# A change to a kernel

A Trainium2 kernel in raw Bass. Each change is traced through the code before it is run; then its result is given, and at the end why.

## The inputs

From the reference program:

~~~python
D_MODEL = 1024
BATCH = 1
SEQ = 256
DEPTH = 2
DEC_BATCH = 1
DEC_SEQ = 512
PAST_LEN = 128
GRID_W = 64
N_MIXERS = 2
N_RET_LAYERS = (DEPTH + 1) // 2
N_NA_LAYERS = DEPTH // 2
RET_HEADS = 4
RET_QK_DIM = D_MODEL // RET_HEADS
RET_V_DIM = 2 * D_MODEL // RET_HEADS
RET_CHUNK = 128
ROPE_THETA = 10000.0
NA_HEADS = 16
NA_HEAD_DIM = D_MODEL // NA_HEADS
NA_MAX_ROWS = 8
NA_WIN_COLS = 16
NA_Q_COLS = 16
NA_BAND_COLS = 32
N_EXPERTS = 16
EC_CAPACITY = 2
D_FF_EXPERT = D_MODEL
PLE_DIM = 256
NORM_EPS = 1e-6
kernel_name = "hybrid_retention_natten_ec_encoder"
F32 = jnp.float32
_drawn_inputs = setup_inputs
def setup_inputs(seed: int = 0) -> dict:
    key = jax.random.key(seed)
    ks = jax.random.split(key, 24)
    def nrm(k, shape, scale):
        return jax.random.normal(k, shape, F32) * scale
    def gain(k, shape):
        return 1.0 + 0.05 * jax.random.normal(k, shape, F32)
    D = D_MODEL
    base_logit = jnp.asarray(np.log(2.0 ** (5 + np.arange(RET_HEADS)) - 1.0), F32)
    return {
        "x_prompt": nrm(ks[0], (BATCH, SEQ, D), 1.0),
        "x_sample": nrm(ks[1], (DEC_BATCH, DEC_SEQ, D), 1.0),
        "p_prompt": nrm(ks[2], (DEPTH, BATCH, SEQ, PLE_DIM), 1.0),
        "p_sample": nrm(ks[3], (DEPTH, DEC_BATCH, DEC_SEQ, PLE_DIM), 1.0),
        "ret_w_in": nrm(ks[4], (N_RET_LAYERS, D, 6 * D), D ** -0.5),
        "ret_decay_logit": base_logit[None, None, :] + nrm(ks[5], (N_RET_LAYERS, 2, RET_HEADS), 0.1),
        "ret_gn_w": gain(ks[6], (N_RET_LAYERS, 2 * D)),
        "ret_w_out": nrm(ks[7], (N_RET_LAYERS, 2 * D, D), (2 * D) ** -0.5),
        "na_w_in": nrm(ks[8], (N_NA_LAYERS, D, 3 * D), D ** -0.5),
        "na_rpb": nrm(ks[9], (N_NA_LAYERS, NA_HEADS, 2 * NA_MAX_ROWS - 1, 2 * NA_WIN_COLS - 1), 0.1),
        "na_w_out": nrm(ks[10], (N_NA_LAYERS, D, D), D ** -0.5),
        "mix_norm": gain(ks[11], (DEPTH, D)),
        "ffn_norm": gain(ks[12], (DEPTH, D)),
        "ple_norm": gain(ks[13], (DEPTH, D)),
        "router_w": nrm(ks[14], (DEPTH, D, N_EXPERTS), D ** -0.5),
        "exp_w_gate": nrm(ks[15], (DEPTH, N_EXPERTS, D, D_FF_EXPERT), D ** -0.5),
        "exp_w_up": nrm(ks[16], (DEPTH, N_EXPERTS, D, D_FF_EXPERT), D ** -0.5),
        "exp_w_down": nrm(ks[17], (DEPTH, N_EXPERTS, D_FF_EXPERT, D), D_FF_EXPERT ** -0.5),
        "ple_w_up": nrm(ks[18], (DEPTH, PLE_DIM, D), PLE_DIM ** -0.5),
        "ple_w_gate": nrm(ks[19], (DEPTH, D, D), D ** -0.5),
        "final_norm": gain(ks[20], (D,)),
    }
def setup_inputs(seed=0):
    import zlib
    import numpy as np
    out = dict(_drawn_inputs(seed))
    spreads = {}
    factors = {'na_rpb': 3.38, 'ple_norm': 3.877}
    for name, (base, spread) in spreads.items():
        noise = np.random.default_rng([zlib.crc32(name.encode()), seed]).standard_normal(out[name].shape)
        drawn = base * np.exp(spread * noise) if base else spread * noise
        out[name] = __import__('jax').numpy.asarray(drawn.astype(out[name].dtype))
    for name, factor in factors.items():
        out[name] = (out[name] * factor).astype(out[name].dtype)
    return out
~~~

## The kernel

This version passes the check below. Parts that the changes do not touch are left out, as marked.

~~~python
from contextlib import ExitStack
import numpy as np
import concourse.bass as bass
from concourse import mybir
ALU = mybir.AluOpType
ACT = mybir.ActivationFunctionType
AX_X = mybir.AxisListType.X
F32 = mybir.dt.float32
F32R = mybir.dt.float32r
BF16 = mybir.dt.bfloat16
U32 = mybir.dt.uint32
P = 128
D = 1024
DT = D // P
SEQ_P, SEQ_S = 256, 512
TOK = SEQ_P + SEQ_S
TT = TOK // P
GROUPS = [(0, SEQ_P), (SEQ_P, SEQ_S)]
HALF = 512
EPS = 1e-6
RET_HEADS, RET_DK, RET_DV = 4, 256, 512
UNITS = [(0, 0), (0, 1), (1, 0), (1, 1), (2, 0), (2, 1), (3, 1), (3, 0)]
# ... lines 23 to 50 left out
class Plan:
# ... lines 52 to 54 left out
    def add(self, phase, keys, passes=1):
        places = [place for _, place in keys]
        local = {}
        for key, place in keys:
            local[place] = local.get(place, 0) + 1
            per = places.count(place) if passes > 1 else 0
            self.where[phase, key] = (place, self.count[place] + local[place], per)
        for place, n in local.items():
            self.count[place] += n * passes
    def get(self, phase, key, i):
        place, first, per = self.where[phase, key]
        return place, first, per, at(first, per, i)
# ... lines 67 to 80 left out
def chunk_count(phase, c, i=0):
    return {"first": c + 1, "moe": at(c + 9, 12, i), "last": 12 * (EXPERTS - 1) + c - 3,
            "down": 12 * EXPERTS + c - 11}[phase]
def used_count(phase, c, i=0):
# ... lines 85 to 87 left out
def psum_keys(keys):
    return [(k, n % 8) for n, k in enumerate(keys)]
# ... lines 90 to 96 left out
def ret_keys():
    keys = norm_keys(0, (0, 1)) + [("qk", 0, f) for f in range(4)]
    for u in range(len(UNITS)):
# ... lines 100 to 105 left out
        keys += [("lg", 1), ("o", u, 0), ("lt", 1), ("o", u, 1), ("aff", 1)] if u == LAST else [("o", u, t) for t in range(nt)]
        keys += [("tr", u, t) for t in range(nt - 1)]
        keys += [("qk", u + 1, f) for f in range(4)] if u < LAST else []
        keys += [("tr", u, nt - 1)]
# ... lines 110 to 117 stand in the diff
        if k[:3] == "out":
            keys.append(("out", int(k[3]), int(k[4])))
        elif k[:4] == "norm":
            keys += norm_keys(4, (int(k[4]),))
# ... lines 122 to 128 left out
        seq += [("qk0", u + 1), ("qk1", u + 1)] if u < LAST else []
        seq += [("o0", u), ("o1", u)]
    return seq
RET_CHUNKS = ret_chunks()
# ... lines 133 to 149 stand in the diff
                out.append((phase, chunk, k, before))
    return out
def na_step(u, more):
# ... lines 153 to 163 stand in the diff
    for u in range(NA_STEPS):
        score, trans, out, _, dense, _ = na_step(u, more)
        if score:
            keys.append(("s", u))
# ... lines 168 to 171 left out
        if dense and dense[1][0] == 0:
            keys.append(dense[0])
# ... lines 174 to 176 left out
    for k in keys:
        kind = k[0] if k[0] in place else "dense"
        n = seen.get(kind, 0)
        seen[kind] = n + 1
        banks = place.get(kind, [6, 7])
        out.append((k, banks[n % len(banks)]))
    return out
def build(nc, x_prompt, x_sample, p_prompt, p_sample, ret_w_in, ret_decay_logit, ret_gn_w, ret_w_out,
# ... lines 185 to 188 left out
    with ctx:
# ... lines 190 to 205 left out
        xt = [put(f"xt{k}", [P, DT, TOK], 96 + 24 * k, F32R) for k in range(2)]
        w_parts = [put(f"w_parts{k}", [P, 2, 2048], kb, F32R) for k, kb in enumerate((96, 112, 128, 160))]
        resid = put("resid", [P, TT, D], 144)
        xn = put("xn", [P, 2, D], 168)
        xn_first = [put(f"xn_first{t}", [P, D], kb) for t, kb in enumerate((64, 68, 72, 76, 60, 84))]
        xn_mid = [put(f"xn_mid{t}", [P, D], kb) for t, kb in enumerate((176, 180, 60, 84, 168, 192))]
        xn_late = [put(f"xn_late{t}", [P, D], kb) for t, kb in enumerate((168, 172, 66, 70, 74, 78))]
# ... lines 213 to 230 left out
        r_og = [put(f"r_og{t}", [P, 512], kb) for t, kb in enumerate((184, 186, 192, 194))]
        r_gn = put("r_gn", [P, 2 * D], 168)
        m_x = put("m_x", [CAP, D], 144)
        m_silu = put("m_silu", [CAP, 2, HALF], 148)
# ... lines 235 to 239 left out
        m_at = [[put(f"m_at{l}{g}", [EXPERTS, GROUPS[g][1]], kb + 2 - 2 * g) for g in range(2)]
                for l, kb in enumerate((188, 196))]
        m_lg = [put(f"m_lg{l}", [P, TT, EXPERTS], kb) for l, kb in enumerate((191, 199))]
        e_w = [put(f"e_w{c}", [P, 2, 2048], kb, F32R) for c, kb in enumerate((16, 74, 176, 16, 32))]
# ... lines 244 to 246 left out
        e_sig = put("e_sig", [P, 2, HALF], 90)
        n_qk = [put(f"n_qk{k}", [P, 4, TOK], kb, F32R) for k, kb in enumerate((48, 188))]
# ... lines 249 to 254 left out
        n_w = [put(f"n_w{f}", [P, 2, 2048], kb, F32R) for f, kb in enumerate((48, 176))]
# ... lines 256 to 279 left out
        bank = [ctx.enter_context(nc.psum_tensor(f"bank{b}", [P, HALF], F32)) for b in range(8)]
# ... lines 281 to 283 left out
        def plan_moe(l):
            psum.add(f"route{l}", ([((k, t, c), (2 * t + c) % 4) for k, t, c in norm_keys(1, (0, 1))] if l == 0 else []) +
                     [(("lg", 0), 4), (("lt", 0), 5), (("aff", 0), 4), ("gate", 6), ("idx", 7)])
            psum.add(f"rows{l}", moe_x)
            psum.add(f"first{l}", moe_gu + moe_x)
            psum.add(f"moe{l}", moe_gu + moe_h + moe_x + moe_y, EXPERTS - 2)
            psum.add(f"last{l}", moe_gu + moe_h + moe_y)
            psum.add(f"down{l}", [("h0", 4), ("h1", 5)] + moe_y)
        def plan_ple(l):
            keys = [(("u", t, f), (2 * t + f) % 4) for t in range(TT) for f in range(2)]
            keys += [(("T2", t, c), 4 + c) for t in range(2) for c in range(2)]
            for t in range(TT):
                keys += [(("g", t, f), (2 * t + k) % 4) for k, f in enumerate(halves(t))]
# ... lines 297 to 300 left out
            psum.add(f"ple{l}", keys)
        def plan_inputs(l):
            psum.add(f"inputs{l}", [(("pt", j), j) for j in range(TT // 2)])
        def halves(t):
            return (0, 1) if t < TT - 1 else (1, 0)
        psum.add("ret", psum_keys(ret_keys()))
# ... lines 307 to 309 left out
        psum.add("na0", [(k, 6 + n % 2) for n, k in enumerate(NA_NEXT)])
        psum.add("tail3", [(("T3", TT - 1, c), 4 + c) for c in range(2)])
        psum.add("na", na_keys(True), QUADS - 1)
        psum.add("nal", na_keys(False))
        psum.add("naout", psum_keys(late_keys()))
# ... lines 315 to 317 left out
        for l in range(2):
            slot.add(f"moe{l}", [(c, c) for c in range(8)], EXPERTS)
            slot.add(f"moe{l}", [(c, c) for c in range(8, 12)], EXPERTS - 1)
            slot.add(f"end{l}", [(c, LAST_DOWN[c]) for c in range(8, 12)])
        chunks = {"ret": [], "ple": [], "na": [], "naout": []}
        for kind, u in RET_CHUNKS:
# ... lines 324 to 337 left out
        def plan_chunks(phase, kind, passes=1):
# ... lines 339 to 358 left out
        ret_th, ple_th, na_th = sem("ret_th"), [sem(f"ple_th{l}") for l in range(2)], sem("na_th")
        na_tl = sem("na_tl")
# ... lines 361 to 399 left out
        def fill(pe, phase, key, i=0):
# ... lines 401 to 404 left out
        def filled(eng, phase, key, i=0):
            b, _, _, n = psum.get(phase, key, i)
            eng.wait_ge(bank_full[b], n)
            return bank[b], bank_free[b]
        def matmuls_done(eng, phase, key, i=0):
            b, _, _, n = psum.get(phase, key, i)
            eng.wait_ge(bank_full[b], n)
        def drained(eng, phase, key, i=0):
            b, _, _, n = psum.get(phase, key, i)
            eng.wait_ge(bank_free[b], n)
        def split_done(eng, l, phase, c, i=0):
            eng.wait_ge(moe_wl[l], chunk_count(phase, c, i))
        def parts_used(eng, l, phase, c, i=0):
# ... lines 418 to 431 left out
        def raw_free(eng, phase, c, i=0):
            _, _, _, n = splits_n.get(phase, (c, pieces_of(phase) - 1), i)
            eng.wait_ge(part_l, n)
        def part_free(eng, phase, end_phase, c, i=0, kind=None, before=0):
            end = chunks[kind or phase][c][1]
            if end is None:
                _, first, per, _ = goes_on.get(phase, c, 0)
                eng.wait_ge(part_used, at(first - before * per, per, i))
            else:
                b, first, per, _ = psum.get(end_phase, end, 0)
                eng.wait_ge(bank_full[b], at(first - before * per, per, i))
        def piece(phase, k, n=2048):
            w = n // pieces_of(phase)
            return slice(k * w, (k + 1) * w)
        def high_of_chunk(act, phase, c, i=0, dst=None, pieces=None):
# ... lines 447 to 453 left out
        def low_of_chunk(dve, phase, c, i=0, dst=None, pieces=None):
            b = buffer_of(phase, c)
            high, low = (d_parts[:, b, 0, :], d_parts[:, b, 1, :]) if dst is None else dst
            for k in pieces or range(pieces_of(phase)):
                cols = piece(phase, k)
                dve.wait_ge(part_h, splits_n.get(phase, (c, k), i)[3])
# ... lines 460 to 501 left out
        def _(sp):
            sp.dma_start(lgt[:, 0, :], ret_decay_logit.rearrange("a b h -> a (b h)").broadcast_to([P, 8]))\
                .then_inc(decay_in, 16)
            sp.dma_start(resid[:, 0:2, :], x_prompt[0].rearrange("(t p) d -> p t d", p=P)).then_inc(x_in[0], 16)
# ... lines 506 to 514 left out
            def ret_chunk(c):
                w = ret_w_in[0]
                kind, u = RET_CHUNKS[c]
                h, half = UNITS[u][0], int(kind[-1])
# ... lines 519 to 534 left out
            for c in range(len(RET_CHUNKS)):
# ... lines 536 to 541 left out
                if c == 3:
                    sp.dma_start(resid[:, 2:TT, :], x_sample[0].rearrange("(t p) d -> p t d", p=P)).then_inc(x_in[1], 16)
# ... lines 544 to 638 left out
        def _(pool):
# ... lines 640 to 663 left out
            def stored_group(l, g):
# ... lines 665 to 667 left out
                if l:
# ... lines 669 to 671 left out
                    for t in GROUP_TILES[g]:
                        pool.dma_start(by_tile(rows_summed[l])[t - a], resid[:, t, :]).then_inc(resid_saved[l], 16)
                else:
                    by_tile = lambda x: x[first:first + n, :].rearrange("(t p) d -> t p d", p=P)
                    pool.wait_ge(norm_sq[m], nth(m, z - 1))
                    pool.dma_start(rows_summed[l][first:first + n, :].rearrange("(t p) d -> p t d", p=P),
                                   resid[:, a:z, :]).then_inc(resid_saved[l], 16)
# ... lines 679 to 681 left out
            def mixture(l, order):
# ... lines 683 to 694 left out
                def scatter(phase, i, n, rows=m_y):
# ... lines 696 to 701 left out
                    nc.gpsimd.indirect_dma_start(
                        out=rows_summed[l], out_offset=bass.IndirectOffsetOnAxis(ap=idx_out[:, :], axis=0),
                        in_=rows[:, :], in_offset=None, compute_op=ALU.add).then_inc(moe_added[l], 16)
# ... lines 705 to 773 left out
        def _(act):
            def resid_wait(n, t):
# ... lines 776 to 784 left out
                else:
                    drained(act, "naout", ("out", t, 1))
            def squares(n, t):
                resid_wait(n, t)
                if t >= 2 and n in (2, 5):
                    matmuls_done(act, f"ple{n // 3}", ("T2", t - 2, 1))
                nc.scalar.activation(normed(n, t), resid[:, t, :], ACT.Square,
                                     accum_out=sumsq[:, t:t + 1]).then_inc(norm_sq[n], 1)
# ... lines 793 to 889 left out
            def mixture(l, order):
# ... lines 891 to 894 left out
                def split(c, loads, free=None):
                    place = LAST_DOWN[c] if loads == "end" else c
                    act.wait_ge(slot_full[place], 16 * slot.get(f"end{l}", c, 0)[1] if loads == "end"
# ... lines 898 to 905 left out
                def expert(phase, i, n):
                    more = phase in ("first", "moe")
# ... lines 908 to 933 left out
                    if more:
# ... lines 935 to 939 left out
                    if more:
# ... lines 941 to 943 left out
                def output(phase, f, i, n):
                    b, done = filled(act, f"{phase}{l}", f"y{f}", i)
                    if f == 0 and phase == "down":
                        drained(act, f"last{l}", "u1")
                    elif f == 0:
                        act.wait_ge(moe_y_free[l], at(1, 1, n))
                    hold(act)
                    nc.scalar.mul((m_y2 if phase == "down" else m_y)[:, f * HALF:(f + 1) * HALF], b[0:CAP, :],
# ... lines 952 to 975 left out
                for j in range(TT // 2):
                    b, _ = filled(act, f"inputs{l}", ("pt", j))
# ... lines 978 to 983 left out
            def embedding(l):
                n, phase = 3 * l + 2, f"ple{l}"
                def up(a, z):
                    for k in range(a, z):
                        t, f = k // 2, k % 2
                        b, done = filled(act, phase, ("u", t, f))
                        nc.scalar.copy(e_us[:, t, f * HALF:(f + 1) * HALF], b[:, :]).then_inc(done, 1)
                def gate(t, k):
                    f = halves(t)[k]
                    if t:
                        act.wait_ge(ple_gated[l], 2 * t + k - 1)
                    b, done = filled(act, phase, ("g", t, f))
# ... lines 996 to 999 left out
                squares(n, 0)
                up(6, 9)
                high_columns(n, 0, phase, "T2")
                squares(n, 1)
# ... lines 1004 to 1007 left out
                for t in range(TT):
                    if t + 2 < TT:
                        squares(n, t + 2)
# ... lines 1011 to 1021 left out
                    squares(n + 1, t)
            for t in range(2):
                squares(1, t)
# ... lines 1025 to 1030 left out
            def product_out(phase, key, q, i=0):
                kind, k = key
                a, w = (0, SEQ_P) if kind[0] == "n" else (SEQ_P, SEQ_S)
                if kind[-1] == "k":
                    b, _ = filled(act, phase, key, i)
# ... lines 1036 to 1039 left out
                elif kind[-1] == "v" and k % 2 == 0:
                    b, done = filled(act, phase, key, i)
# ... lines 1042 to 1050 left out
            def attended(t):
                drained(act, "nal", ("o", t))
                nc.scalar.copy(xt[0][:, :, t * P:(t + 1) * P], n_ot[:, :, t * P:(t + 1) * P]).then_inc(na_th, 1)
            def attention(phase, q, i):
                n = len(na_units())
                for u in range(NA_STEPS):
                    score, trans, _, close, _, ready = na_step(u, phase == "na")
                    if ready:
                        product_out(phase, ready, q, i)
                    if trans and u % 2 == 0:
                        w = NA_KEYS[trans[0]][1] * P
                        b, done = filled(act, phase, ("pt", u - 2), i)
# ... lines 1063 to 1072 left out
                    for ph, c, k, before in na_pieces(u, phase == "na"):
                        if k == 0:
                            matmuls_done(act, phase, before, i)
                        high_of_chunk(act, ph, c, i, pieces=[k])
                    if close and close[1] == QUAD - 1:
                        t = close[0]
                        act.wait_ge(na_upper, at(t + 1, TT, q))
                        b, done = filled(act, phase, ("o", t), i)
# ... lines 1081 to 1087 stand in the diff
            attention("nal", QUADS - 1, 0)
# ... lines 1089 to 1104 stand in the diff
            exponents(1, 0)
            mixture(1, 1)
            embedding(1)
        @block.tensor
        def _(pe):
            def transposes(phase, key, srcs, i=0, w=P):
                b, full = fill(pe, phase, key, i)
                for c, src in enumerate(srcs):
# ... lines 1113 to 1129 left out
            def logits(l, g):
                columns_ready(1 + 3 * l, GROUP_TILES[g])
                first, n = GROUPS[g]
                part_products([rw_parts[k][:, l, :, :] for k in range(2)], lambda k, m, j: xt[k][:, j, first:first + n],
# ... lines 1134 to 1141 left out
            def affinities(l, g):
                pe.wait_ge(moe_aff[l], 2 - g)
                b, full = fill(pe, route_phase(l, g), ("aff", g))
                for k, t in enumerate(GROUP_TILES[g]):
                    last = nc.tensor.transpose(b[0:EXPERTS, k * P:(k + 1) * P], m_lg[l][:, t, :], ident[:, :])
                last.then_inc(full, 1)
            def part_products(parts, x, phase, keys, tiles, weights_stay, first, last, i=0, done=None, m=P):
                for n, key in enumerate(keys):
                    if first:
                        b, full = fill(pe, phase, key, i)
                    else:
                        b, full = bank[psum.get(phase, key, i)[0]], bank_full[psum.get(phase, key, i)[0]]
                    for j in range(tiles):
                        for wk, xk in ((0, 0), (1, 0), (0, 1)):
                            w = parts[wk][:, j, :]
                            y = x(xk, n, j)
                            lhs, rhs = (parts[wk][:, j, weights_stay(n)], y) if weights_stay else (y, w)
                            ins = nc.tensor.matmul(b[0:m, 0:rhs.shape[-1]], lhs, rhs,
                                                   start=(first and j == 0 and wk == xk == 0),
                                                   stop=(last and j == tiles - 1 and xk == 1))
                    if last:
                        ins.then_inc(full, 1)
                if not last and done is not None:
                    ins.then_inc(done, 1)
            def chunk_parts(phase, c, i=0, tiles=4, wide=HALF, dst=None):
                pe.wait_ge(part_l, splits_n.get(phase, (c, pieces_of(phase) - 1), i)[3])
                both = (d_parts[:, buffer_of(phase, c), :, :] if dst is None else dst[:, :, :])[:, :, 0:tiles * wide]
                return [both[:, k, :].rearrange("p (t f) -> p t f", t=tiles) for k in range(2)]
            pe.wait_ge(ident_set, 2)
            def two_chunks(kind, u, keys, x, weights_stay=None, between=None):
                for half in range(2):
                    part_products(chunk_parts("ret", ret_chunk_at(f"{kind}{half}", u)), lambda k, a, j: x(k, a, 4 * half + j),
                                  "ret", keys, 4, weights_stay, half == 0, half == 1, 0, part_used)
                    if half == 0 and between:
                        between()
            def queries_keys(u, between=None):
                _, _, first, n, _ = unit(u)
                two_chunks("qk", u, [("qk", u, f) for f in range(4)], lambda k, a, j: xt[k][:, j, first:first + n],
# ... lines 1180 to 1185 left out
            for u in range(len(UNITS)):
                h, g, first, n, nt = unit(u)
                columns = lambda k, t, j: xt[k][:, j, first + t * P:first + (t + 1) * P]
# ... lines 1189 to 1194 left out
                for t in range(nt):
                    part_products([x[:, :, t * P:(t + 1) * P] for x in keys], lambda k, a, j: queries[k][:, j, :], "ret",
# ... lines 1197 to 1200 left out
                part_products(chunk_parts("ret", ret_chunk_at("g0", u)), columns, "ret", gates, 4, None, True, False, 0,
# ... lines 1202 to 1208 left out
                for t in range(nt):
                    part_products(r_v, lambda k, a, j: r_s[k][:, j, t * P:(t + 1) * P], "ret", [("o", u, t)], nt, None,
# ... lines 1211 to 1216 left out
                parts = chunk_parts("ret", ret_chunk_at("g1", u))
                for t in range(nt):
                    part_products(parts, lambda k, n, j: xt[k][:, 4 + j, first + t * P:first + (t + 1) * P],
# ... lines 1220 to 1230 left out
                for f in range(2):
                    parts = chunk_parts("ret", ret_chunk_at(f"o{f}", u))
                    for t in range(nt):
                        if f == 0:
                            drained(pe, "ret", ("tr", u, t))
                        part_products(parts, lambda k, a, j: r_ot[k][:, j, t * P:(t + 1) * P], "ret",
                                      [("out", u, t, f)], 4, None, True, True)
            def mixture(l):
# ... lines 1239 to 1251 left out
                def product_of_parts(phase, key, lhs, i, between=None):
                    both = [fill(pe, f"{phase}{l}", f"{key}{f}", i) for f in range(2)]
                    for k in range(4):
                        c = 4 * MOE_USES.index(key) + k
                        pe.wait_ge(moe_wl[l], chunk_count(phase, c, i))
                        w = w_parts[c % RING][:, :, :].rearrange("p k (j f) -> p k j f", f=D)
                        for f, (b, full) in enumerate(both):
                            for j in range(2):
                                for x, part in ((0, 0), (1, 0), (0, 1)):
                                    last = nc.tensor.matmul(b[:, :], lhs[x][:, 2 * k + j, :],
                                                            w[:, part, j, f * HALF:(f + 1) * HALF],
# ... lines 1263 to 1274 left out
                def expert(phase, i, n):
                    x = m_hidt if phase == "first" else m_xt
                    def hidden():
                        for f in range(2):
                            if phase == "moe":
                                b, done, _, _ = psum.get(f"first{l}", f"u{f}", 0)
# ... lines 1281 to 1318 left out
            def embedding(l):
# ... lines 1320 to 1322 left out
                def up(a, z):
                    for k in range(a, z):
# ... lines 1325 to 1327 left out
                        part_products([u[:, :, f * HALF:(f + 1) * HALF] for u in parts[0]],
                                      lambda k, n, j: e_pt[k][:, j, t * P:(t + 1) * P], phase, [("u", t, f)], 2, None,
                                      True, True)
                pe.wait_ge(part_l, splits_n.get(phase, (0, 0), 0)[3])
# ... lines 1332 to 1335 left out
                for t in range(TT):
                    for c in range(2):
                        drained(pe, phase, ("T2", t, c))
                    for f in halves(t):
                        for half in range(2):
                            c = 1 + 2 * f + half
                            if t == 0:
                                pe.wait_ge(part_l, splits_n.get(phase, (c, 0), 0)[3])
                            part_products(parts[c], lambda k, m, j: xt[k][:, 4 * half + j, t * P:(t + 1) * P], phase,
                                          [("g", t, f)], 4, None, half == 0, half == 1)
# ... lines 1346 to 1355 left out
            norm_columns(1, (0, 1))
            mixture(0)
            embedding(0)
            units = na_units()
# ... lines 1360 to 1365 stand in the diff
                        part_products(half_parts, lambda k, m, j: xt[k][:, 4 * half + j, first:first + w], phase, [key], 4,
                                      lambda m: slice(n % 2 * P, (n % 2 + 1) * P), half == 0, half == 1, i)
                    else:
                        part_products(half_parts, lambda k, m, j: xt[k][:, 4 * half + j, n * P:(n + 1) * P], phase, [key], 4,
                                      None, half == 0, half == 1, i)
            def chunk_of(key, phase, q, i):
                kind, n = key
# ... lines 1373 to 1378 stand in the diff
                for c in range(2):
                    drained(pe, "ple0", ("T3", t, c))
            for k, key in enumerate(NA_NEXT):
                dense(key, (0, 1), "na0", chunk_parts("na0", k // 2, 0, DT, 256))
# ... lines 1383 to 1387 left out
            def attention(phase, q, i):
                for u in range(NA_STEPS):
# ... lines 1390 to 1394 left out
                    if u == 2 * QUAD:
                        dense(*product_now, phase, chunk_of(product_now[0], phase, q, i), i)
                        drained(pe, phase, ("qk", 3), i)
                    if score and score[1] % 2 == 0:
# ... lines 1399 to 1401 left out
                        for qk, kk in ((0, 0), (1, 0), (0, 1)):
                            for k, (b, full) in enumerate(both):
# ... lines 1404 to 1434 left out
                    if product_now and u != 2 * QUAD:
                        dense(*product_now, phase, chunk_of(product_now[0], phase, q, i), i)
            with pe.Fori(0, QUADS - 1) as q:
                attention("na", q, q)
            attention("nal", QUADS - 1, 0)
            out_parts = []
            for k in OUT_ORDER:
                if k[:3] == "out":
                    t, f = int(k[3]), int(k[4])
# ... lines 1444 to 1450 stand in the diff
                elif k[:4] == "norm":
                    norm_columns(4, (int(k[4]),))
                else:
                    {"lg": logits, "lt": logit_tiles, "aff": affinities}[k[:-1]](1, 1)
# ... lines 1455 to 1457 left out
        def _(dve):
            chain = Chain(dve, dve_step)
            v = nc.vector
            def scaled(n, t):
                if nth(n, t) == 1 and n == 0:
                    dve.wait_ge(first_gain_in, 16)
                elif nth(n, t) == 1:
                    dve.wait_ge(gain_in[n % 2], 16 * ((n + 1) // 2))
                dve.wait_ge(norm_rs[n], nth(n, t))
                v.scalar_tensor_tensor(out=normed(n, t), in0=resid[:, t, :], scalar=rstd[:, t:t + 1],
                                       in1=gain[:, n % 2, :], op0=ALU.mult, op1=ALU.mult)\
                    .then_inc(norm_rows[n], 1)
            def low_columns(n, t, phase, kind):
                for c in range(2):
                    b, done = filled(dve, phase, (kind, t, c))
                    dve.wait_ge(norm_hi[n], 2 * nth(n, t) + c - 1)
                    at_tile = (slice(None), slice(4 * c, 4 * c + 4), slice(t * P, (t + 1) * P))
                    v.tensor_tensor(xt[1][at_tile], b[:, :].rearrange("p (f n) -> p f n", f=4),
                                    xt[0][at_tile].bitcast(F32), ALU.subtract).then_inc(done, 1)
# ... lines 1477 to 1483 left out
            chain.link(v.tensor_scalar(s2, y, 2.0, None, ALU.add))
# ... lines 1485 to 1488 left out
            for k in range(17, 1, -2):
                chain.link(v.scalar_tensor_tensor(out=p, in0=p, scalar=1.0 / k, in1=s2, op0=ALU.add, op1=ALU.mult))
            chain.link(v.scalar_tensor_tensor(out=p, in0=p, scalar=1.0, in1=s, op0=ALU.add, op1=ALU.mult))
            chain.link(v.tensor_scalar(s, x, 0.0, None, ALU.min))
            chain.link(v.scalar_tensor_tensor(out=lg[:], in0=p, scalar=-2.0, in1=s, op0=ALU.mult, op1=ALU.add))
# ... lines 1494 to 1503 left out
            def rotary(u):
                n = unit(u)[3]
                for j in range(2):
                    t0, t1, t2, t3 = (r_tmp[:, k, 0:n] for k in range(4))
                    b, done = filled(dve, "ret", ("qk", u, 2 * j))
                    chain.link(v.tensor_tensor(t0, b[:, 0:n], cos_t[:, 0:n], ALU.mult))
                    v.tensor_tensor(t2, b[:, 0:n], sin_t[:, 0:n], ALU.mult).then_inc(done, 1)
                    b, done = filled(dve, "ret", ("qk", u, 2 * j + 1))
# ... lines 1512 to 1516 left out
                    v.tensor_tensor(turned[:, 1, :], t2, t3, ALU.add).then_inc(ret_rot, 1)
# ... lines 1518 to 1524 left out
            def values_low(u):
                for t in range(unit(u)[4]):
                    b, done = filled(dve, "ret", ("v", u, t))
# ... lines 1528 to 1535 left out
            def decayed(u):
                n, nt = unit(u)[3:]
                dve.wait_ge(strip_set, UNITS[u][0] + 1)
                for t in range(nt):
                    b, done = filled(dve, "ret", ("s", u, t))
# ... lines 1541 to 1543 left out
            def centred(u, t):
                h, _, first, _, _ = unit(u)
                k = first // P + t
                b, done = filled(dve, "ret", ("o", u, t))
# ... lines 1548 to 1560 left out
            def transposed(u, t):
                b, done = filled(dve, "ret", ("tr", u, t))
# ... lines 1563 to 1566 left out
            def added(u, t, f):
                b, done = filled(dve, "ret", ("out", u, t, f))
                r = resid[:, unit(u)[2] // P + t, f * HALF:(f + 1) * HALF]
                v.tensor_tensor(r, r, b[:, :], ALU.add).then_inc(done, 1)
# ... lines 1571 to 1575 left out
            def shifted_logits(l, g):
                x, smax, _, _ = of_group(l, g)
                b, done = filled(dve, route_phase(l, g), ("lt", g))
# ... lines 1579 to 1583 left out
            def normalised(l, g):
                x, _, ssum, srec = of_group(l, g)
                dve.wait_ge(moe_exp[l], 2 - g)
                chain.link(v.tensor_reduce(ssum, x, AX_X, ALU.add))
                chain.link(v.reciprocal(srec, ssum))
                v.tensor_tensor(x, x, wide(srec), ALU.mult).then_inc(moe_aff[l], 1)
            def by_expert(l, g):
                b, done = filled(dve, route_phase(l, g), ("aff", g))
# ... lines 1592 to 1602 left out
            def eight_best(l, g, k):
                c, n = (k * 8 if g else CAP_S + k * 8), (CAP_P, CAP_S)[g]
                a = m_at[l][g][:, :]
                chain.link(v.max(out=top_v[:, c:c + 8], in_=a))
                chain.link(v.max_index(out=top_i[:, c:c + 8], in_max=top_v[:, c:c + 8], in_values=a))
                if k * 8 + 8 < n:
                    chain.link(v.match_replace(out=a, in_to_replace=top_v[:, c:c + 8], in_values=a, imm_value=-1.0))
            def sample_rows():
                s = slice(0, CAP_S)
                chain.link(v.tensor_copy(top_f[:, s], top_i[:, s]))
                chain.link(v.tensor_scalar(top_f[:, s], top_f[:, s], float(SEQ_P), None, ALU.add))
# ... lines 1614 to 1677 left out
            scaled(1, 2)
            low_ret("v1", LAST)
            scaled(1, 3)
            low_ret("g0", LAST)
            values_low(LAST)
            for t in (4, 5):
                scaled(1, t)
# ... lines 1685 to 1698 left out
            eight_best(0, 1, 0)
            gated(LAST, 1)
            transposed(LAST, 0)
            eight_best(0, 1, 1)
            transposed(LAST, 1)
            low_ret("o1", LAST)
            eight_best(0, 1, 2)
            for t in range(2):
                added(LAST, t, 0)
            eight_best(0, 1, 3)
            for t in range(2):
                added(LAST, t, 1)
            eight_best(0, 1, 4)
            for t in range(2):
                scaled(1, t)
            eight_best(0, 1, 5)
            for t in range(2):
                norm_low(1, t)
            for k in (6, 7):
                eight_best(0, 1, k)
# ... lines 1719 to 1722 left out
            for k in range(CAP_P // 8):
                eight_best(0, 0, k)
            gates_and_rows(0)
            def mixture(l, order):
                def low(phase, key, i, parts, c, count):
                    b, done = filled(dve, phase, key, i)
# ... lines 1729 to 1738 left out
                def hidden(phase, f, i):
                    drained(dve, f"{phase}{l}", f"g{f}", i)
                    b, done = filled(dve, f"{phase}{l}", f"u{f}", i)
                    v.tensor_tensor(m_hid[:, f * HALF:(f + 1) * HALF], m_silu[:, f, :], b[0:CAP, :], ALU.mult)\
# ... lines 1743 to 1777 left out
            def embedding_weights(l):
                low_of(l, 0)
                for j in range(TT // 2):
                    b, done = filled(dve, f"inputs{l}", ("pt", j))
# ... lines 1782 to 1785 left out
            def embedding(l):
                n, phase = 3 * l + 2, f"ple{l}"
                def gated(t, k):
                    f, u = halves(t)[k], 2 * t + k
                    cols = slice(f * HALF, (f + 1) * HALF)
# ... lines 1791 to 1794 left out
                    v.tensor_tensor(resid[:, t, cols], resid[:, t, cols], e_us[:, t, cols], ALU.add)\
# ... lines 1796 to 1798 left out
                for t in range(2):
                    scaled(n, t)
# ... lines 1801 to 1803 left out
                for t in range(TT):
                    if t + 2 < TT:
                        scaled(n, t + 2)
# ... lines 1807 to 1814 left out
                    if l == 0 and t:
                        low_columns(n + 1, t - 1, phase, "T3")
                    scaled(n + 1, t)
            mixture(0, 0)
# ... lines 1819 to 1824 stand in the diff
                if kind[-1] == "k":
                    b, done = filled(dve, phase, key, i)
                    dve.wait_ge(na_high, high_count(phase, key, i))
                    high, low = (x[:, k, a:a + w] for x in n_qk)
                    if k < 2:
                        v.scalar_tensor_tensor(out=low, in0=b[:, 0:w], scalar=NA_DH ** -0.5, in1=high.bitcast(F32),
                                               op0=ALU.mult, op1=ALU.subtract).then_inc(done, 1)
                    else:
                        v.tensor_tensor(low, b[:, 0:w], high.bitcast(F32), ALU.subtract).then_inc(done, 1)
# ... lines 1834 to 1839 stand in the diff
            for f in range(2, 4):
                product_out("na0", ("nqk", f))
            low_of_chunk(dve, "na0", 3)
            low_columns(3, TT - 1, "tail3", "T3")
            product_out("na0", ("nv", 1))
            def masked(u, q):
# ... lines 1846 to 1852 left out
                                         (ROWS_S, COLS_S, WIDE_S, 0))[g]
                bb = bias[:, h, lo:lo + rows * wide_].rearrange("p (r k c) -> p k r c", r=rows, c=cols)
                rel = k0 - t + 1
                by_row = lambda x: x.rearrange("p (k r c) -> p k r c", k=nk, c=cols)
# ... lines 1857 to 1863 stand in the diff
            def attention(phase, q, i):
                for u in range(NA_STEPS):
                    score, trans, _, _, _, ready = na_step(u, phase == "na")
                    if phase == "nal" and u - 1 in NA_ATTENDED:
                        attended(NA_ATTENDED[u - 1])
                    if ready and u == 2 * QUAD:
                        product_out(phase, ready, i)
                    if score:
# ... lines 1872 to 1876 left out
                        b, done = filled(dve, phase, ("s", u), i)
# ... lines 1878 to 1881 left out
                        v.tensor_tensor_reduce(out=n_s[:, u % 2, 0:w], in0=b[:, 0:w], in1=n_b[:, u % 2, 0:w], scale=-1.0,
                                               scalar=-3 * MASKED, op0=ALU.add, op1=ALU.min,
# ... lines 1884 to 1894 left out
                    if ready and u != 2 * QUAD:
                        product_out(phase, ready, i)
                    if trans and u % 2 == 1:
                        w = NA_KEYS[trans[0]][1] * P
                        b, done = filled(dve, phase, ("pt", u - 2), i)
# ... lines 1900 to 1904 left out
                attention("na", q, q)
                chain.leave(QUADS - 1)
            attention("nal", QUADS - 1, 0)
            for c in range(2, 4):
# ... lines 1909 to 1922 stand in the diff
            scaled(4, 3)
            for t in (4, 5):
                closed(t, 0)
                norm_low(4, t - 2)
# ... lines 1927 to 1949 stand in the diff
            normalised(1, 0)
            sample_rows()
            by_expert(1, 0)
            for k in range(CAP_P // 8):
                eight_best(1, 0, k)
# ... lines 1955 to 1958 left out
def shape_constants():
    half = RET_DK // 2
# ... lines 1961 to 1972 left out
    assert mask.shape[1] == MASK_W and half == P
# ... lines 1974 to 1979 left out
def kernel(**inputs):
# ... lines 1981 to 1986 left out
    given.update(shape_constants())
    for name, a in given.items():
# ... lines 1989 to 1991 left out
        args.append(nc.dram_tensor(name, (1, rows, D), F32, kind="ExternalOutput").ap())
# ... lines 1993 to 1995 left out
~~~

## The check

Each version is built for the chip and then run in the instruction-level simulator with its race detector on. The run must end, and the outputs must be finite and agree with the reference within bounds. A version can fail by a data race, a semaphore race, a deadlock, NaN or inf, wrong values, a read of memory that it has not written, or a refusal by the build. The simulator fills memory that was never written with NaN and refuses most reads of bytes that still belong to an earlier tile.

## Change 1, to the kernel above

~~~diff
--- before.py
+++ after.py
@@ -110,8 +110,9 @@
         keys += [("out", u, t, f) for f in range(2) for t in range(nt)]
     return keys
 OUT_TILES = (2, 3, 4, 5, 0, 1)
-OUT_ORDER = ["out20", "out30", "out21", "out31", "out40", "norm2", "out41", "norm3", "out50", "norm4", "out51", "out00",
-             "norm5", "out10", "lg1", "out01", "lt1", "aff1", "out11", "norm0", "norm1"]
+READY_TILES = (0, 1, 2, 3, 4, 5)
+OUT_ORDER = ["out20", "out30", "out21", "out31", "out40", "norm2", "out41", "norm3", "out50", "norm4", "out51", "out01",
+             "norm5", "out11", "lg1", "norm0", "lt1", "norm1", "aff1"]
 def late_keys():
     keys = []
     for k in OUT_ORDER:
@@ -133,17 +134,22 @@
 def na_units():
     return [(t, h) for t in range(TT) for h in range(QUAD)]
 NA_STEPS = TT * QUAD + 4
-NA_ATTENDED = {22: 2, 25: 3}
+NA_ATTENDED = {12: 0, 14: 1, 22: 2, 25: 3}
 NA_DENSE = {2 * f + half: (("qk", f), (half,)) for f in range(4) for half in range(2)}
 NA_DENSE.update({8: (("v", 2), (0, 1)), 9: (("v", 3), (0, 1)), 10: (("v", 4), (0,)), 11: (("v", 4), (1,)),
                  12: (("v", 5), (0,)), 13: (("v", 5), (1,))})
 NA_NEXT = [("nqk", f) for f in range(4)] + [("nv", t) for t in range(2)]
 NA_DENSE.update({15 + 2 * k + half: (key, (half,)) for k, key in enumerate(NA_NEXT) for half in range(2)})
+LAST_DENSE = {u: work for u, work in NA_DENSE.items() if u < 10}
+LAST_DENSE.update({11: (("v", 4), (0,)), 13: (("v", 4), (1,)), 15: (("v", 5), (0,)), 17: (("v", 5), (1,)),
+                   19: (("out", 0), (0,)), 21: (("out", 1), (0,)), 23: (("out", 0), (1,)), 25: (("out", 1), (1,))})
+def dense_at(u, more):
+    return (NA_DENSE if more else LAST_DENSE).get(u)
 NA_SPLITS = [((0, 1, 2, 2), ("s", 0)), ((4, 5, 6, 6), ("qk", 1)), ((8, 9, 10, 11), ("qk", 3)),
              ((14, 15, 16, 17), ("v", 5)), ((19, 20, 21, 21), ("nqk", 1)), ((23, 24, 25, 26), ("nqk", 3))]
 def na_pieces(u, more):
     out = []
-    for c, (steps, before) in enumerate(NA_SPLITS):
+    for c, (steps, before) in enumerate(NA_SPLITS if more else NA_SPLITS[0:3] + [((18, 19, 20, 21), ("v", 5))]):
         for k, step in enumerate(steps):
             if step == u and (more or c < 4):
                 phase, chunk = ("na", c) if more else ("nal", c) if c < 2 else ("naout", c - 2)
@@ -153,11 +159,9 @@
     units = na_units()
     n = len(units)
     part = lambda k: units[k] if 0 <= k < n else None
-    dense = NA_DENSE.get(u)
-    if dense and not more and dense[0][0][0] == "n":
-        dense = None
-    before = NA_DENSE.get(u - 1)
-    ready = before[0] if before and before[1][-1] == 1 and (more or before[0][0][0] != "n") else None
+    dense = dense_at(u, more)
+    before = dense_at(u - 1, more)
+    ready = before[0] if before and before[1][-1] == 1 else None
     return part(u), part(u - 2), part(u - 4) if u % 2 == 0 else None, part(u - 4), dense, ready
 def na_keys(more):
     keys = []
@@ -1081,7 +1085,8 @@
                         nc.scalar.copy(n_ot[:, bass.ds(q * 2, 2), t * P:(t + 1) * P],
                                        b[:, 0:2 * P].rearrange("p (f n) -> p f n", f=2)).then_inc(done, 1)
                     if phase == "nal" and u in NA_ATTENDED:
-                        matmuls_done(act, "nal", ("v", 5))
+                        if NA_ATTENDED[u] >= 2:
+                            matmuls_done(act, "nal", ("v", 5))
                         attended(NA_ATTENDED[u])
             with act.Fori(0, QUADS - 1) as q:
                 attention("na", q, q)
@@ -1089,16 +1094,16 @@
             matmuls_done(act, "nal", ("o", TT - 1))
             for c in range(2, 4):
                 high_of_chunk(act, "naout", c, dst=n_w[c - 2][:, 0, :])
-            for t in OUT_TILES[2:]:
+            for t in READY_TILES[4:]:
                 attended(t)
             act.wait_ge(na_tl, TT)
             for t in OUT_TILES[0:4]:
                 squares(4, t)
                 norm_high(4, t)
+            for t in OUT_TILES[4:]:
+                squares(4, t)
             logit_rows(1, 1)
             exponents(1, 1)
-            for t in OUT_TILES[4:]:
-                squares(4, t)
             for t in OUT_TILES[4:]:
                 norm_high(4, t)
             logit_rows(1, 0)
@@ -1360,6 +1365,12 @@
             def dense(key, halves, phase, parts, i=0):
                 kind, n = key
                 first, w = (0, SEQ_P) if kind[0] == "n" else (SEQ_P, SEQ_S)
+                if kind == "out":
+                    pe.wait_ge(na_tl, READY_TILES.index(n) + 1)
+                    for half in halves:
+                        part_products(chunk_parts("naout", half), lambda k, m, j: xt[k][:, 4 * half + j, n * P:(n + 1) * P],
+                                      phase, [key], 4, None, half == 0, half == 1, i)
+                    return
                 for half in halves:
                     half_parts = [x[:, 4 * half:4 * half + 4, :] for x in parts]
                     if kind[-1] == "k":
@@ -1373,6 +1384,8 @@
                 if kind == "qk" and n < 2:
                     pe.wait_ge(part_l, at(splits_n.get("na0", (3, 3), 0)[1], splits_n.get("na", (5, 3), 0)[2], q))
                     return [d_parts[:, buffer_of("na0", 3), k, :].rearrange("p (t f) -> p t f", t=DT) for k in range(2)]
+                if kind == "out":
+                    return None
                 c = {"qk": 0, "v": 1, "nqk": 2 + n // 2, "nv": 4}[kind]
                 return chunk_parts(phase, c, i, DT, 256)
             for t in range(2):
@@ -1444,7 +1457,7 @@
                     if len(out_parts) == 2 * f:
                         out_parts += [chunk_parts("naout", c, dst=None if f == 0 else n_w[c - 2]) for c in (2 * f, 2 * f + 1)]
                     if f == 0:
-                        pe.wait_ge(na_tl, OUT_TILES.index(t) + 1)
+                        pe.wait_ge(na_tl, READY_TILES.index(t) + 1)
                     for half in range(2):
                         part_products(out_parts[2 * f + half], lambda k, n, j: xt[k][:, 4 * half + j, t * P:(t + 1) * P],
                                       "naout", [("out", t, f)], 4, None, half == 0, half == 1)
@@ -1819,6 +1832,10 @@
             embedding_weights(0)
             embedding(0)
             units = na_units()
+            def closed(t, f, phase="naout", key=None):
+                b, done = filled(dve, phase, key or ("out", t, f))
+                r = resid[:, t, f * HALF:(f + 1) * HALF]
+                v.tensor_tensor(r, r, b[:, :], ALU.add).then_inc(done, 1)
             def product_out(phase, key, i=0):
                 kind, k = key
                 a, w = (0, SEQ_P) if kind[0] == "n" else (SEQ_P, SEQ_S)
@@ -1834,6 +1851,8 @@
                 elif kind[-1] == "v" and k % 2 == 1:
                     b, done = filled(dve, phase, key, i)
                     v.tensor_copy(n_v[:, k, :], b[:, 0:256]).then_inc(done, 1)
+                elif kind == "out":
+                    closed(k, 0, phase, key)
             for f in range(2):
                 product_out("na0", ("nqk", f))
             low_of_chunk(dve, "na0", 2)
@@ -1857,7 +1876,7 @@
                 v.tensor_tensor(by_row(n_b[:, u % 2, 0:nk * P]), by_row(mask[:, m0:m0 + nk * P]), bb[:, rel:rel + nk],
                                 ALU.add).then_inc(na_mask, 1)
             def attended(t):
-                dve.wait_ge(na_th, OUT_TILES.index(t) + 1)
+                dve.wait_ge(na_th, READY_TILES.index(t) + 1)
                 s_t = slice(t * P, (t + 1) * P)
                 v.tensor_tensor(xt[1][:, :, s_t], n_ot[:, :, s_t], xt[0][:, :, s_t].bitcast(F32), ALU.subtract)\
                     .then_inc(na_tl, 1)
@@ -1909,14 +1928,8 @@
                 low_of_chunk(dve, "naout", c, dst=(n_w[c - 2][:, 0, :], n_w[c - 2][:, 1, :]))
             for t in (4, 5):
                 attended(t)
-            def closed(t, f):
-                b, done = filled(dve, "naout", ("out", t, f))
-                r = resid[:, t, f * HALF:(f + 1) * HALF]
-                v.tensor_tensor(r, r, b[:, :], ALU.add).then_inc(done, 1)
             for t in (2, 3):
                 closed(t, 0)
-            for t in (0, 1):
-                attended(t)
             closed(2, 1)
             scaled(4, 2)
             closed(3, 1)
@@ -1927,23 +1940,18 @@
                 closed(t, 1)
                 scaled(4, t)
             norm_low(4, 4)
-            closed(0, 0)
+            closed(0, 1)
             norm_low(4, 5)
-            closed(1, 0)
+            closed(1, 1)
+            for t in range(2):
+                scaled(4, t)
             shifted_logits(1, 1)
             normalised(1, 1)
-            closed(0, 1)
             by_expert(1, 1)
-            for k in range(2):
-                eight_best(1, 1, k)
-            closed(1, 1)
-            scaled(4, 0)
-            eight_best(1, 1, 2)
-            scaled(4, 1)
-            eight_best(1, 1, 3)
+            eight_best(1, 1, 0)
             for t in range(2):
                 norm_low(4, t)
-            for k in range(4, 7):
+            for k in range(1, 7):
                 eight_best(1, 1, k)
             shifted_logits(1, 0)
             eight_best(1, 1, 7)
~~~

### Trace

1. Hunks in order.
 - `OUT_ORDER` loses `out00` and `out10`. `out01` and `out11` move up, and `norm0`, `norm1` now interleave with `lt1`, `aff1`. `READY_TILES` is new.
 - `NA_ATTENDED` gains 12:0 and 14:1. `LAST_DENSE` moves v4 to steps 11/13, v5 to 15/17, and adds ("out",0) at 19/23 and ("out",1) at 21/25.
 - The fourth split of the last pass moves to steps 18 to 21. `na_step` reads `dense_at`.
 - ACT: the v5 wait is limited to tiles 2 and up, the tail attends 4 and 5 only, and `squares(4, 0..1)` moves ahead of `logit_rows(1, 1)`.
 - PE: `dense` gains "out", `chunk_of` returns None for it, and the `na_tl` count follows `READY_TILES`.
 - DVE: `closed` moves up with a phase, `product_out` gains "out", `attended` counts by `READY_TILES`, and the tail is reordered.

2. Steps of the last pass. `na_units` uses `QUAD` heads per tile. Taking QUAD = 4 (16 heads; dense entries reach step 26), there are 28 steps. A tile closes at u-4 = 4t+3, so tile 0 closes at 7, tile 1 at 11, tile 2 at 15 and tile 3 at 19. ACT attends 0 at 12 and 1 at 14, behind `drained(act, "nal", ("o", t))`. Both come after their close. `n_ot` for the last q is then complete for that tile.

3. Does `attended(0)` overwrite `xt[0]` columns that PE still reads? The remaining dense work on the old contents, qk and v2 to v5, reads columns from 256 on. The old contents of columns 0:256 are read only by "nqk" and "nv", which the last pass lacks. Their last reads are in the preceding "na" pass, before PE fills ("o",0) of "nal". ACT has seen that through the bank count. DVE's write of `xt[1]` follows `na_th`, so it inherits the order. Dropping the v5 wait for tiles 0 and 1 is therefore sound; tiles 2 and 3 keep it, because v4 and v5 read sample columns.

4. Counts of `na_th` and `na_tl`. ACT order: 0 (12), 1 (14), 2 (22), 3 (25), 4, 5. DVE attends one step later, at 13, 15, 23, 26, then 4, 5. The waits are index+1 in `READY_TILES`: 1, 2, 3, 4, 5, 6. PE's out20 waits for 3 and out50 for 6. `act.wait_ge(na_tl, TT)` is 6, and six increments exist.

5. Is V late for its user? The PE waits on V are left out. `rel = k0 - t + 1` indexes the bias from 0, so keys start no lower than t-1. A band of 32 columns round 16 query columns touches at most tiles t-1 to t+1. Tile 2 needs v2, v3 (steps 8, 9). Tile 3's first output is at step 16 and needs v4: its second half is issued at 13 and ACT copies it at 14. Tile 4's first output is at 20 and needs v5: issued at 17, copied by DVE at 18. Nothing waits on a later step.

6. Dense banks. Keys enter at their first half: qk0 to qk3, v2 to v5, out0, out1, alternating 6,7 provided the kind is not in the hidden `place`. out0 is in bank 6, out1 in bank 7. The accumulation order is out0 half 0 (19), out1 half 0 (21), out0 half 1 (23), out1 half 1 (25). Two groups are open together, and the Trainium skill's PSUM page says `first_mm` clears bits over the written bank and quadrants. The banks differ, so neither start clears the other. Bank 6's former user v4 is freed at 14, bank 7's v5 at 18.

7. Weights for these. naout chunk 0 splits at 8,9,10,11 after ("qk",3). Chunk 1 formerly split at 14 to 17 after v5, which now ends at 17. The new row starts at 18 with `matmuls_done(... ("v", 5))` and ends at 21. Chunk 1 is first needed at PE step 23, behind `chunk_parts` and its `part_l` wait. Chunk 0 is needed at 19. Split order is unchanged. K index `4 * half + j` and columns f = 0 agree with chunks 0 and 1.

8. `product_out` with "out". On DVE the last letter is neither k nor v, so `closed(k, 0, phase, key)` runs at steps 24 and 26, after halves at 23 and 25. It adds 512 PSUM columns to 512 resid columns in float32, with one PSUM input, which is legal. ACT's visible branches do nothing for it; lines 1042 to 1050 are left out. `closed` is defined before its first use.

9. Late PSUM list, with each norm giving two keys. out20 0, out30 1, out21 2, out31 3, out40 4, norm2 5/6, out41 7, norm3 0/1, out50 2, norm4 3/4, out51 5, out01 6, norm5 7/0, out11 1, lg1 2, norm0 3/4, lt1 5, norm1 6/7, aff1 0. The `out_parts` loads still trigger at out20 and out21.

10. Can the tail cycle? DVE: closed(0,1), norm_low 5, closed(1,1), scaled 0 and 1, shifted, normalised, by_expert. ACT: norm_high 5, squares 0 and 1 behind the drains of out01 and out11, then logit rows. PE: out01, norm5, out11, lg1, norm0, lt1, norm1, aff1.
 - norm0 needs scaled 0, which needs ACT's squares, which need closed(0,1). All come earlier.
 - lt1 needs ACT's logit rows, issued after squares. shifted_logits comes after both scaled.
 - norm1's banks 6/7 were freed by closed(0,1) and norm_low 5; aff1's bank 0 by norm_low 5.
 - by_expert precedes norm_low 0 and 1, but aff1 does not use banks 3, 4, 6 or 7. No cycle.

11. Is the norm order kept? Squares, scaled, transposes, high and low all go 2,3,4,5,0,1 as before. `norm_high(4, 0)` overwrites xt columns 0:128 after norm0's transposes, which PE issues after out01. Matmuls complete in program order, so those reads are over.

12. Is resid read too early? `squares(4, 1)` waits on out11's bank 1, while the first half was added under bank 7 in "nal". Does that order it? PE refilled bank 7 for out41 only after that free, and `closed(4, 1)` follows that fill on DVE. closed(1,1), whose free ACT awaits, is later still. Tile 0 closes likewise through bank 6 (norm2).

13. Early `squares(4, 0)` writes `xn_late[0]` at 168 KB. Attention's last work has ended by `matmuls_done("o", TT-1)` and six `na_tl`. The logit row buffers of this layer are placed at 196 and 198 KB.

14. Removed keys. ("out",0,0) and ("out",1,0) no longer exist in "naout". Visible users ask only for ("out",t,1) or for listed keys. The `chunks["naout"]` ends (lines 324 to 337) are left out; a hard-wired ("out",1,0) there would stop the build if a wait looked it up, but no printed line shows it.

15. Weighing. Nothing printed races, cycles or reads unwritten bytes. The riskiest new access is the early overwrite of `xt` columns 0:256 in the last pass, closed by `drained(act, "nal", ("o", t))` together with the absence of "n" products. Next is the moved chunk 1 split, closed by its ("v",5) wait. The forecast is a pass, with the unseen chunk ends as the remaining doubt.

Verdict before the run: it passes the check (chance of passing: 77 in 100).

### Result

The version passed the check. It also gave the right result on a Trainium2 chip.

## Why change 1 passed

A near version deadlocked:

~~~text
DeadlockException: Deadlock detected!
simulate(): machine quiescent with 24 timeline(s) still parked — deadlock:
  core 0 I-1245: parked on SemWait { wait: SyncWait { sync_type: semaphore, id: 164, ant_name: Some("norm_sq4"), wait_mode: sem_ge_imm, wait_value: Some(5), wait_reg: None }, receive_overhead_ns: 35 }
  core 0 I-13841: parked on SemWait { wait: SyncWait { sync_type: semaphore, id: 171, ant_name: Some("norm_rs4"), wait_mode: sem_ge_imm, wait_value: Some(5), wait_reg: None }, receive_overhead_ns: 7 }
[cut]
~~~

From that version to this one:

~~~diff
--- before.py
+++ after.py
@@ -113,5 +113,5 @@
 READY_TILES = (0, 1, 2, 3, 4, 5)
 OUT_ORDER = ["out20", "out30", "out21", "out31", "out40", "norm2", "out41", "norm3", "out50", "norm4", "out51", "out01",
-             "norm5", "out11", "lg1", "lt1", "aff1", "norm0", "norm1"]
+             "norm5", "out11", "lg1", "norm0", "lt1", "norm1", "aff1"]
 def late_keys():
     keys = []
@@ -1101,8 +1101,8 @@
                 squares(4, t)
                 norm_high(4, t)
+            for t in OUT_TILES[4:]:
+                squares(4, t)
             logit_rows(1, 1)
             exponents(1, 1)
-            for t in OUT_TILES[4:]:
-                squares(4, t)
             for t in OUT_TILES[4:]:
                 norm_high(4, t)
~~~

The place closest to breaking is the tail, where DVE now issues `scaled(4, t)` for tiles 0 and 1 before `shifted_logits(1, 1)`. `scaled` runs `dve.wait_ge(norm_rs[n], nth(n, t))`. Tile 0 is fifth in `OUT_TILES`, so the value is 5, and `norm_rs` follows the fifth `norm_sq` increment, which ACT's `squares(4, 0)` makes.

In the near version ACT issued `logit_rows(1, 1)` and `exponents(1, 1)` first. The exponents need the shifted logits, which DVE had queued behind `scaled`. So DVE waited for ACT's squares, and those stood behind exponents that waited for DVE.

The message fits. I-1245 is parked on `norm_sq4` at 5, likely the step that forms `norm_rs`. I-13841 is parked on `norm_rs4` at 5, likely DVE's `scaled(4, 0)`. The message names no engine.

In this version `squares(4, t)` for `OUT_TILES[4:]` stands before `logit_rows(1, 1)`. Those squares need only the drains of out01 and out11, which `closed(0, 1)` and `closed(1, 1)` give ahead of both `scaled` calls. The kernel before the change had ACT's late squares too, but its DVE ran `shifted_logits` and `normalised` before `scaled(4, 0)`.

The rule comes from the code: each engine's in-order stream and its waits. Moving only the `OUT_ORDER` entries was not run; by the code it leaves that cycle standing.

The trace in hindsight. The forecast was right. Step 10 decided it: it set ACT's squares before the logit rows and both `scaled` calls before `shifted_logits`, and found each need met earlier. One reason in step 3 is wrong, though its conclusion holds: v4 and v5 read the columns of tiles 4 and 5 (`n * P`), not those of tiles 2 and 3. Columns 256:512 are read by the qk products, v2 and v3, which PE issues before v5, so the kept ACT wait on ("v", 5) covers those reads. Recounted: the banks of step 9 (norm0 3/4, lt1 5, norm1 6/7, aff1 0) and steps 23 and 25 for the second halves both hold. Step 5's reach of t-1 to t+1 was partly inferred, since the PE waits on V are left out. Step 6 assumed the hidden `place`, and step 2 assumed QUAD = 4. Step 14's doubt about the chunk ends is settled by the build and the pass.

To carry over. When work on one engine is moved ahead of a hand-off to another, trace what the moved wait needs on that other engine, and check that its producer is not queued behind the work that awaits the hand-off.
